# A change to a kernel

A Trainium2 kernel in Tile for eight cores. Each change is traced through the code before it is run; then its result is given, and at the end why.

## The inputs

From the reference program:

~~~python
D_MODEL = 1024
BATCH = 1
SEQ = 1024
DEPTH = 2
GRID_W = 64
CTX_LEN = 256
EPS = 1e-6
Q_BLOCK = 128
ROPE_THETA = 10000.0
F32 = jnp.float32
POOL_WINDOWS = (2, 4, 8, 16)
POOL_GROUP = D_MODEL // 8
POOL_WIDTH = POOL_GROUP * len(POOL_WINDOWS)
DIFF_HEADS = 4
DIFF_HEAD_DIM = 64
DIFF_V_DIM = 2 * DIFF_HEAD_DIM
DIFF_QK_WIDTH = DIFF_HEADS * 2 * DIFF_HEAD_DIM
DIFF_WIDTH = DIFF_HEADS * DIFF_V_DIM
AB_IN_WIDTH = POOL_WIDTH + 2 * DIFF_QK_WIDTH + DIFF_WIDTH
AB_OUT_WIDTH = POOL_WIDTH + DIFF_WIDTH
MLA_HEADS = 16
MLA_NOPE = 64
MLA_ROPE = 32
MLA_QK = MLA_NOPE + MLA_ROPE
MLA_V = 64
MLA_Q_RANK = 384
MLA_KV_RANK = 256
FFN_HIDDEN = -(-(8 * D_MODEL) // (3 * 256)) * 256
N_AB = (DEPTH + 1) // 2
N_MLA = DEPTH // 2
kernel_name = "hybrid_pool_diffattn_mla_prefix_dit"
~~~

The reference program's inputs, by name, type and shape, before any split over the cores:

~~~text
x: bfloat16 [1, 1024, 1024]
c: bfloat16 [1, 1024]
ctx: bfloat16 [1, 256, 1024]
c_ctx: bfloat16 [1024]
mod_w: bfloat16 [2, 1024, 6144]
mod_b: bfloat16 [2, 6144]
norm_mix_g: bfloat16 [2, 1024]
norm_ffn_g: bfloat16 [2, 1024]
ffn_w_gate: bfloat16 [2, 1024, 2816]
ffn_w_up: bfloat16 [2, 1024, 2816]
ffn_w_down: bfloat16 [2, 2816, 1024]
ab_w_in: bfloat16 [1, 1024, 2048]
ab_w_out: bfloat16 [1, 1024, 1024]
pool_w: bfloat16 [1, 4, 128, 128]
pool_scale: bfloat16 [1, 512]
diff_q_norm_g: bfloat16 [1, 64]
diff_k_norm_g: bfloat16 [1, 64]
diff_lam_q1: bfloat16 [1, 64]
diff_lam_k1: bfloat16 [1, 64]
diff_lam_q2: bfloat16 [1, 64]
diff_lam_k2: bfloat16 [1, 64]
diff_subln_g: bfloat16 [1, 128]
mla_w_dq: bfloat16 [1, 1024, 384]
mla_q_lat_g: bfloat16 [1, 384]
mla_w_uq: bfloat16 [1, 384, 1536]
mla_w_dkv: bfloat16 [1, 1024, 288]
mla_kv_lat_g: bfloat16 [1, 256]
mla_w_ukv: bfloat16 [1, 256, 2048]
mla_q_norm_g: bfloat16 [1, 96]
mla_k_norm_g: bfloat16 [1, 96]
mla_w_out: bfloat16 [1, 1024, 1024]
~~~

## The kernel

This version passes the check below. Parts that the changes do not touch are left out, as marked.

~~~python
import numpy as np
import concourse.bass as bass
from concourse import mybir
F32 = mybir.dt.float32
BF = mybir.dt.bfloat16
F16 = mybir.dt.float16
FR = mybir.dt.float32r
AF = mybir.ActivationFunctionType
OP = mybir.AluOpType
AX = mybir.AxisListType
ET = mybir.EngineType
DEBUG = False
DBGN = []
P = 128
EPS = 1e-6
GROUPS = [list(range(8))]
KB = 1024
def input_shard_spec():
    return {}
def _rope_tables(n_freq):
    f = (10000.0 ** (-np.arange(n_freq, dtype=np.float32) / np.float32(n_freq))).astype(np.float32)
    t = np.arange(1024)
    ang = np.concatenate([(t // 64).astype(np.float32)[:, None] * f, (t % 64).astype(np.float32)[:, None] * f], -1)
    n = 2 * n_freq
    out = np.zeros((P, 2, 10, n), np.float32)
    out[:, 0, :2] = 1.0
    out[:, 0, 2:] = np.cos(ang).reshape(8, P, n).transpose(1, 0, 2)
    out[:, 1, 2:] = np.sin(ang).reshape(8, P, n).transpose(1, 0, 2)
    return out
# ... lines 30 to 33 left out
        def full(n):
            m = np.zeros((n, n), np.float32)
            for t in range(n):
                lo, hi = max(t - w // 2, 0), min(t - w // 2 + w, n)
                m[lo:hi, t] = 1.0 / (hi - lo)
                m[t, t] -= 1.0
            return m
# ... lines 41 to 47 left out
_SZ = {F32: 4, FR: 4, BF: 2, F16: 2}
class Arena:
    def __init__(self, pool, lo, hi):
        self.pool, self.lo, self.hi, self.cur = pool, lo, hi, lo
    def t(self, shape, dt, name, bufs=1):
        n = _SZ[dt]
        for s in shape[1:]:
            n *= s
        n = (n + 31) // 32 * 32
        assert self.cur + n * bufs <= self.hi, (name, self.cur, n * bufs, self.hi)
        off = self.cur
        self.cur += n * bufs
        if bufs == 1:
            return self.pool.tile(shape, dt, name=name, tag=name, offset=off, bufs=1)
        return [self.pool.tile(shape, dt, name=f"{name}_{i}", tag=f"{name}_{i}", offset=off + i * n, bufs=1) for i in range(bufs)]
def kernel(tc, ins, outs):
    nc = tc.nc
    V, A, G, T, SY = nc.vector, nc.scalar, nc.gpsimd, nc.tensor, nc.sync
    out = outs[0]
    def dbg(name, ap):
        if DEBUG:
            d = nc.dram_tensor("dbg_" + name, list(ap.shape), ap.dtype if ap.dtype != FR else F32, kind="Internal")
            G.dma_start(out=d[tuple(slice(None) for _ in ap.shape)], in_=ap if ap.dtype != FR else ap.bitcast(F32))
            DBGN.append("dbg_" + name)
    def bc(ap, axis, n):
        u = ap.unsqueeze(axis)
        s = list(u.shape)
        s[axis] = n
        return u.to_broadcast(s)
    def allgather(pairs):
        with tc.collective(replica_groups=GROUPS, shared_outs=[d for d, _ in pairs], sems=1) as cc:
            (rv,) = cc.sems
            for d, s in pairs:
                cc.remote_dma_broadcast_einops(d, s, remote_sem=rv, repeat="R p f -> S p R f")
            cc.wait_inc(rv, 16 * len(pairs), acquire=[d for d, _ in pairs])
    def alltoall(dst, src):
        with tc.collective(replica_groups=GROUPS, shared_outs=[dst], sems=1) as cc:
            (rv,) = cc.sems
            cc.remote_dma_broadcast_einops(dst, src, remote_sem=rv, rearrange="R p S f -> S p R f")
            cc.wait_inc(rv, 16, acquire=[dst])
    def rsqrt(dst, src, scale, tmp):
        A.activation(tmp, src, AF.Ln, bias=epsc[0:src.shape[0], :], scale=scale)
        A.activation(dst, tmp, AF.Exp, scale=-0.5)
    def dep(a, b, sync=True):
        tc.add_manual_dep(a.ins, b.ins.name, mybir.DependencyInfo(
            mybir.DependencyClass.Sync if sync else mybir.DependencyClass.NoSync, mybir.DependencyReason.DATA), reason="order")
# ... lines 94 to 99 left out
    with ExitStack() as es:
        pp = es.enter_context(tc.sbuf_pool(name="pp", bufs=1))
        big = es.enter_context(tc.sbuf_pool(name="big", bufs=1))
        psp = es.enter_context(tc.psum_pool(name="psp", bufs=1))
        def bank(i, shape, dt, name):
            return psp.tile(shape, dt, name=name, tag=f"b{i}", bufs=1)
        NRING, NG = 8, 11
        RING0, WD0, LW0, C0, TOP = 0, 64 * KB, 108 * KB, 137 * KB, 196 * KB
        A.preload_act_table_set("natural_log_exp_and_others")
        ident32 = pp.tile([P, P], F32, name="ident32")
        identb = pp.tile([P, P], BF, name="identb")
        ident16 = pp.tile([P, P], F16, name="ident16")
        onesr = pp.tile([P, P], FR, name="onesr")
        epsc = pp.tile([P, 1], F32, name="epsc")
        rowsA = pp.tile([48, P], BF, name="rowsA")
        rowsB = pp.tile([96, P], BF, name="rowsB")
        SY.dma_start(out=rowsA[0:8, :], in_=ins["c"][0].rearrange("(k p) -> k p", p=P))
        A.dma_start(out=ident32[:], in_=eye_d[:, :])
        A.dma_start(out=rowsA[8:16, :], in_=ins["c_ctx"].rearrange("(k p) -> k p", p=P))
        A.dma_start(out=rowsA[16:32, :], in_=ins["norm_mix_g"].rearrange("l (k p) -> (l k) p", p=P))
        A.dma_start(out=rowsA[32:48, :], in_=ins["norm_ffn_g"].rearrange("l (k p) -> (l k) p", p=P))
        A.dma_start(out=rowsB[:, :], in_=ins["mod_b"].rearrange("l (k p) -> (l k) p", p=P))
# ... lines 122 to 125 left out
        vecA = pp.tile([P, 48], F32, name="vecA")
        vecB = pp.tile([P, 96], F32, name="vecB")
        mv = pp.tile([P, 8, 4], F16, name="mv")
        modl = [pp.tile([P, 48, 2], F32, name=f"mod{l}") for l in range(2)]
        G1 = [pp.tile([P, 8, 2], F32, name=f"G1_{l}") for l in range(2)]
        G2 = [pp.tile([P, 8, 2], F32, name=f"G2_{l}") for l in range(2)]
        neglam = pp.tile([P, 1], F32, name="neglam")
        sublng = pp.tile([P, 1], F32, name="sublng")
        hT = pp.tile([P, 8, 160], F32, name="hT")
        sh1 = pp.tile([P, 8, 2], F16, name="sh1")
        shF = [pp.tile([P, 8, 2], F16, name=f"shF{l}") for l in range(2)]
        brow = pp.tile([2, 672], F16, name="brow")
        brT = [pp.tile([2, 2, 512], F16, name="brT")]
        cbt = [pp.tile([P, 4, 2], F16, name=f"cbt{i}") for i in range(2)]
        msk = pp.tile([2, 160], F32, name="msk")
        lg = pp.tile([5, P], BF, name="lg")
        def wslice(w, lo, n):
            return w[:, bass.ds(lo, n)].rearrange("(k p) f -> p k f", p=P)
# ... lines 144 to 201 left out
        PQ = l0.t([P, 10, 320], F32, "PQ")
        qkn = l0.t([P, 10, 2, 65], F32, "qkn")
        UD = l0.t([P, 10, 2, 64], F16, "UD")
        VA = l0.t([P, 10, 129], F16, "VA")
        QT = l0.t([P, 1280], FR, "QT")
        KT = l0.t([P, 1280], FR, "KT")
# ... lines 208 to 217 left out
        def gated(d):
            if gate[0] is not None:
                dep(d, gate[0])
            if chain[0] is not None:
                dep(d, chain[0], False)
            if chain_on[0]:
                chain[0] = d
            return d
        def warm(n, bk, nm, after=None):
            pj = bank(bk, [P, 4, 128], F32, "warm" + nm)
            for i in range(n):
                w_ = T.matmul(pj[:], ident16[:], bc(ident16[:], 1, 4), start=True, stop=True)
                if after is not None and i == 0:
                    dep(w_, after)
        def mod_mms(pm, wm, parts):
            for hf in range(2):
                for q in range(8 * parts):
                    k, hl = q // parts, q % parts
                    T.matmul(pm[:, hf * 2:hf * 2 + 2], wm[:, k, hf * 128:(hf + 1) * 128], mv[:, k, hl * 2:hl * 2 + 2],
                             start=(q == 0), stop=(q == 8 * parts - 1))
        def rope_tab(i, hf):
            sl = slice(hf * 32, hf * 32 + 32)
            so = slice(32 - hf * 32, 64 - hf * 32)
            V.tensor_tensor(tC[:, :, i, sl], rope0[:, 0], bc(growf[:, i, sl], 1, 10), OP.mult)
            G.tensor_tensor(tS[:, :, i, sl], rope0[:, 1], bc((ngrow if hf == 0 else growf)[:, i, so], 1, 10), OP.mult)
        pj_ = {}
        def proj_mm(t, bk, ks):
            if t not in pj_:
                pj_[t] = bank(bk, [P, 512], F32, f"pj{t}")
            for k in ks:
                st_ = aCc[:, k, t * 128:(t + 1) * 128] if t < 2 else aL[k // 4][:, t - 2, k % 4, :]
                T.matmul(pj_[t][:, 0:320], st_, wall[:, k, :], start=(k == 0), stop=(k == 7))
        def proj_ev(t, eng=None):
            if eng is V:
                return V.tensor_copy(PQ[:, t], pj_[t][:, 0:320])
            return A.activation(PQ[:, t], pj_[t][:, 0:320], AF.Copy)
        def rope_a(g, n):
            s = slice(2 * g, 2 * g + 2)
            sq, t1, t2 = sq_[n % 2], t1_[n % 2], t2_[n % 2]
            A.activation(sq[:], PQ[:, s, 0:128], AF.Square)
            src_ = PQ[:, s, 0:128].rearrange("p t (b d) -> p t b d", b=2)
            G.tensor_tensor(t2[:, :, :, 0:32], src_[:, :, :, 32:64], tS[:, s, :, 0:32], OP.mult)
            G.tensor_tensor(t2[:, :, :, 32:64], src_[:, :, :, 0:32], tS[:, s, :, 32:64], OP.mult)
            V.tensor_tensor(t1[:], PQ[:, s, 0:128], tC[:, s].rearrange("p t b d -> p t (b d)"), OP.mult)
            return V.reduce_sum(ssq[:, s], sq[:].rearrange("p t (b d) -> p t b d", b=2), axis=AX.X)
        def rope_b(g, n):
            s = slice(2 * g, 2 * g + 2)
            t1, t2 = t1_[n % 2], t2_[n % 2]
            rsqrt(ssq[:, s], ssq[:, s], 1.0 / 64, lnq[:, s])
            V.tensor_tensor(t1[:], t1[:], t2[:].rearrange("p t b d -> p t (b d)"), OP.add)
            V.tensor_tensor(qkn[:, s, :, 0:64], t1[:].rearrange("p t (b d) -> p t b d", b=2), bc(ssq[:, s], 3, 64), OP.mult)
        def uv(g):
            s = slice(2 * g, 2 * g + 2)
            G.tensor_copy(VA[:, s, 0:128], PQ[:, s, 192:320])
            G.tensor_copy(UD[:, s], bc(PQ[:, s, 128:192], 2, 2))
        def tr_pair(g, n):
            pt = bank(6 + n % 2, [P, 2, 2, 128], F32, f"ptq{g}")
            for b in range(2):
                for i in range(2):
                    T.transpose(out=pt[0:65, b, i, :], in_=qkn[:, 2 * g + i, b, :], identity=ident32[:])
            A.activation(KT[0:65, g * 256:(g + 1) * 256], pt[0:65, 1].rearrange("p a b -> p (a b)"), AF.Copy)
            if n % 2:
                V.tensor_copy(QT[0:65, g * 256:(g + 1) * 256], pt[0:65, 0].rearrange("p a b -> p (a b)"))
            else:
                A.activation(QT[0:65, g * 256:(g + 1) * 256], pt[0:65, 0].rearrange("p a b -> p (a b)"), AF.Copy)
# ... lines 283 to 396 left out
        PT_ = wdA.t([P, 10, 256], F16, "PT", bufs=2)
# ... lines 398 to 411 left out
        def load_gu(l, c, part=None):
            if part == 1:
                gated(SY.dma_start(out=wu_t[l, c][:], in_=ins["ffn_w_up"][l, :, c * 256:(c + 1) * 256].rearrange("(k p) f -> p k f", p=P)))
                return
            o = RING0 + (c % NRING) * 8 * KB
            g_ = big.tile([P, 8, 256], BF, name=f"wg{l}_{c}", tag=f"wg{l}_{c}", offset=o, bufs=1)
            u_ = big.tile([P, 8, 256], BF, name=f"wu{l}_{c}", tag=f"wu{l}_{c}", offset=o + 4 * KB, bufs=1)
            gated(SY.dma_start(out=g_[:], in_=ins["ffn_w_gate"][l, :, c * 256:(c + 1) * 256].rearrange("(k p) f -> p k f", p=P)))
            if part is None:
                gated(SY.dma_start(out=u_[:], in_=ins["ffn_w_up"][l, :, c * 256:(c + 1) * 256].rearrange("(k p) f -> p k f", p=P)))
            wg_t[l, c], wu_t[l, c] = g_, u_
# ... lines 423 to 430 left out
        def l1_latent_loads():
            gated(SY.dma_start(out=wdkv[:], in_=ins["mla_w_dkv"][0].rearrange("(k p) f -> p k f", p=P)))
            gated(SY.dma_start(out=wdq[:], in_=ins["mla_w_dq"][0].rearrange("(k p) f -> p k f", p=P)))
            gated(SY.dma_start(out=wukv[:], in_=wslice(ins["mla_w_ukv"][0], pid * 256, 256)))
            gated(SY.dma_start(out=wuq[:], in_=wslice(ins["mla_w_uq"][0], pid * 192, 192)))
            gated(SY.dma_start(out=lg[0:2, :], in_=ins["mla_kv_lat_g"][0].rearrange("(k p) -> k p", p=P)))
            gated(SY.dma_start(out=lg[2:5, :], in_=ins["mla_q_lat_g"][0].rearrange("(k p) -> k p", p=P)))
# ... lines 438 to 453 left out
        def mod_blocks(bs):
            if bs[0] == 0:
                anch["pm"] = bank(5, [P, 5, 4], F32, "pmx")
            pm = anch["pm"]
            for b in bs:
                mod_mms(pm[:, b], wmx[:, b], 1)
            if bs[-1] == 4:
                anch["pool"] = V.tensor_copy(msx[:].rearrange("p (b f) -> p b f", b=5), pm[:])
# ... lines 462 to 488 left out
        def nk(u):
            return 2 if u == 0 else 10
        def max_pieces(n, after=None):
# ... lines 492 to 498 left out
                    def f(qi=qi, t=t, c=c, nch=nch):
                        w = min(512, w_all - c * 512)
                        sn = bank(sncnt[0] % 3, [P, 512], F32, f"sn{sncnt[0]}")
                        sncnt[0] += 1
                        T.matmul(sn[:, 0:w], QT[:, t * 128:(t + 1) * 128], KT[:, c * 512:c * 512 + w], start=True, stop=True)
                        mxt = mx_[(2 * n + qi) % 3]
                        r_ = V.reduce_max(mxt[:, c:c + 1], sn[:, 0:w], axis=AX.X)
                        if after is not None:
                            dep(r_, after)
                        if c == nch - 1:
                            V.reduce_max(mn_[n % 3][:, qi, 64:65], mxt[:, 0:nch], axis=AX.X, negate=True)
                    out_.append(f)
            return out_
        def max_tr(n):
            u = units[n]
            pm = bank(6, [P, 2, 128], F32, f"pmn{n}")
            for qi in range(2):
                T.transpose(out=pm[0:65, qi, :], in_=mn_[n % 3][:, qi, :], identity=ident32[:])
            A.activation(QT[64:65, u * 256:(u + 1) * 256], pm[64:65].rearrange("p a b -> p (a b)"), AF.Copy)
        def st_group(n, g):
            u = units[n]
            st = bank(3 + stcnt[0] % 2, [P, 2, 256], F32, f"st{stcnt[0]}")
            stcnt[0] += 1
            for j in range(2):
                i = 2 * g + j
                T.matmul(st[:, j, :], KT[:, i * 128:(i + 1) * 128], QT[:, u * 256:(u + 1) * 256], start=True, stop=True)
            return A.activation(PT_[n % 2][:, 2 * g:2 * g + 2, :], st[:], AF.Exp)
# ... lines 526 to 531 left out
                    def f(qi=qi, i=i):
                        T.matmul(po[:, qi, 0:129], PT_[n % 2][:, i, qi * 128:(qi + 1) * 128], VA[:, i, :], start=(i == 0), stop=(i == nk(u) - 1))
                    out_.append(f)
            def fin():
                V.reciprocal(rc_[n % 2][:].unsqueeze(2), po[:, :, 128:129])
                V.tensor_tensor(on_[n % 2][:], po[:, :, 0:128], bc(rc_[n % 2][:], 2, 128), OP.mult)
            def tr():
                pt = bank(6, [P, 2, 128], F16, f"pto{n}")
                for qi in range(2):
                    T.transpose(out=pt[:, qi, :], in_=on_[n % 2][:, qi, :], identity=ident16[:])
                if u == 0:
                    A.activation(osend[:, :, 128:160], pt[:].rearrange("p t (s f) -> p (t s) f", s=4), AF.Copy)
                else:
                    A.activation(osend[:, 2 * u - 2:2 * u, 0:128], pt[:], AF.Copy)
            return out_, fin, tr
        pw_ = {}
        def wo_mm(ms, ks):
            for m in ms:
                if m // 3 not in pw_:
                    pw_[m // 3] = bank((7, 5, 6)[m // 3], [P, 3, 160], F32, f"pwo{m // 3}")
            for k in ks:
                for m in ms:
                    w_ = T.matmul(pw_[m // 3][:, m % 3, :], wo[:, k, m * 128:(m + 1) * 128], mix[:, k, :], start=(k == 0 and m % 3 == 0),
                                  stop=(k == 7), skip_group_check=True)
            return w_
        cbn = [0]
        def row_bias(nm, bks, nv, col, parts, dst, off):
# ... lines 559 to 562 left out
            def mm(i):
                if i == 0:
                    t[0] = bank(bks[0], [P, 4, 2], F32, "c" + nm)
                w_, j, wd_ = tl[i]
                for k in range(8):
                    T.matmul(t[0][0:wd_, i, 0:nv], w_[:, k, j:j + wd_], col[:, k, 0:nv], start=(k == 0), stop=(k == 7))
                if i == n - 1:
                    full = n if wd_ == 128 else n - 1
                    V.tensor_copy(cb_[:, 0:full, 0:nv], t[0][:, 0:full, 0:nv])
                    if full < n:
                        V.tensor_copy(cb_[0:wd_, full, 0:nv], t[0][0:wd_, full, 0:nv])
            def row():
                pr = bank(bks[1], [2, 512], F32, nm)
                for i, (_, _, wd_) in enumerate(tl):
                    T.matmul(pr[0:nv, i * 128:i * 128 + wd_], cb_[0:wd_, i, 0:nv], ident16[0:wd_, 0:wd_], start=True, stop=True)
                m = (n - 1) * 128 + tl[-1][2]
                V.tensor_copy(dst[:, off:off + m], pr[0:nv, 0:m])
            return [lambda i=i: mm(i) for i in range(n)] + [row]
        brF = {0: brT[0], 1: brT[0][0:1]}
        def ffn_bias(l, c, bks):
            return row_bias(f"pfb{l}_{c}", bks, 2 if l == 0 else 1, shF[l], (wg_t[l, c], wu_t[l, c]), brF[l][:, c], 0)
        def spread(ops, n):
            for _ in range(min(n, len(ops))):
                ops.pop(0)()
        def ffn_tiles(l, NT, ar):
            t = {}
            t["fT"] = ar.t([P, 8, NT], F16, f"fT{l}")
            t["hid"] = ar.t([P, 22, NT], F16, f"hid{l}")
            return t
        wd_t = {}
        stt = {}
        def load_wd(l, b):
            w_ = big.tile([P, 22, 256], BF, name=f"wd{l}_{b}", tag=f"wd{l}_{b}", offset=WD0 + b * 11 * KB, bufs=1)
            for q in range(2):
                gated(SY.dma_start(out=w_[:, q * 11:(q + 1) * 11], in_=ins["ffn_w_down"][l, q * 1408:(q + 1) * 1408, b * 256:(b + 1) * 256].rearrange("(k p) f -> p k f", p=P)))
            wd_t[l, b] = w_
        def ffn(l, NT, ar, tt, residual, started, after_gu, pre_block, after_block):
# ... lines 600 to 614 left out
            def gu_banks(c):
                bg, bu = ((1, 3), (2, 4), (5, 6))[c % 3]
                pgu[c] = (bank(bg, [P, 2, NT], F32, f"pg{l}_{c}"), bank(bu, [P, 2, NT], F32, f"pu{l}_{c}"))
            ORD = [0, 3, 6, 1, 4, 7, 2, 5]
            def gu_k(c, k, src, fin):
                for w_, p_ in zip((wg_t[l, c], wu_t[l, c]), pgu[c]):
                    for i in range(2):
                        T.matmul(p_[:, i, :], w_[:, k, i * 128:(i + 1) * 128], src[:, k, :], start=(k == ORD[0] and i == 0), stop=(fin and k == ORD[7]),
                                 skip_group_check=True)
            def first(k):
                if k == ORD[0]:
                    gu_banks(0)
                T.matmul(pss[:, 0:NT], onesr[:], hsq[:, k], start=(k == ORD[0]), stop=(k == ORD[7]))
                gu_k(0, k, hGf, False)
            LAG = 3
            for n, m in enumerate(ORD):
                residual(m)
                A.activation(hsq[:, m], hT[:, m, 0:NT], AF.Square)
                if n % 2:
                    A.activation(hGf[:, m, 0:128], hT[:, m, 0:128], AF.Copy, scale=Gv[:, m, 0:1])
                else:
                    V.tensor_scalar(hGf[:, m, 0:128], hT[:, m, 0:128], Gv[:, m, 0:1], None, op0=OP.mult)
# ... lines 637 to 643 left out
            for k in ORD:
                gu_k(1, k, hGf, False)
            A.activation(ln[:], pss[:, 0:NT], AF.Ln, bias=epsc[:], scale=1.0 / 1024)
            if nv == 2:
# ... lines 648 to 652 left out
            for c in range(2):
                for gi in range(2):
                    for i in range(2):
                        o = gi * 256 + i * 128
                        T.matmul(pgu[c][gi][:, i, :], brF[l][:, c, o:o + 128], st2[:], start=False, stop=True, skip_group_check=True)
            for n, k in enumerate(ORD):
                V.tensor_tensor(hg[:, k], hT[:, k, 0:NT], rs[:], OP.mult)
# ... lines 660 to 668 left out
            for c in range(NG):
# ... lines 670 to 673 left out
                else:
                    gu_banks(c)
                    g_in, u_in = pgu[c]
                    if c == 2:
                        for k in ORD:
                            gu_k(c, k, fT, True)
                    else:
                        for w_, p_ in ((wg_t[l, c], g_in), (wu_t[l, c], u_in)):
# ... lines 682 to 684 left out
                if c < 3:
                    load_gu(l, NRING + c)
                elif c < 7 and l == 0:
                    load_wd(l, c - 3)
                sg, gu = sg_[c % 2], gu_[c % 2]
# ... lines 690 to 710 left out
        def l1_loads():
# ... lines 712 to 721 left out
            wo1 = st1["wo1"] = big.tile([P, 8, 1024], BF, name="wo1", tag="wo1", offset=LW0, bufs=1)
# ... lines 723 to 733 left out
            G.tensor_tensor(gcol[0:64, :], gcq[:, 0:1], gcq[:, 1:2], OP.mult)
            tCq = cA.t([P, 8, 32], F32, "tCq")
            tSq = cA.t([P, 8, 32], F32, "tSq")
            tCk = cA.t([P, 10, 32], F32, "tCk")
            tSk = cA.t([P, 10, 32], F32, "tSk")
            for hf in range(2):
                a, o_ = hf * 16, 16 - hf * 16
                sl = slice(a, a + 16)
                G.tensor_tensor(tCq[:, :, sl], rope1[:, 0, 2:10], bc(gf[:, 0, 64 + a:80 + a], 1, 8), OP.mult)
                G.tensor_tensor(tCk[:, :, sl], rope1[:, 0], bc(gf[:, 1, 64 + a:80 + a], 1, 10), OP.mult)
                sg0 = ngf[:, 0, o_:o_ + 16] if hf == 0 else gf[:, 0, 64 + o_:80 + o_]
                sg1 = ngf[:, 1, o_:o_ + 16] if hf == 0 else gf[:, 1, 64 + o_:80 + o_]
                G.tensor_tensor(tSq[:, :, sl], rope1[:, 1, 2:10], bc(sg0, 1, 8), OP.mult)
                G.tensor_tensor(tSk[:, :, sl], rope1[:, 1], bc(sg1, 1, 10), OP.mult)
            lgT = cA.t([P, 5], F32, "lgT")
            wukf = cA.t([P, 2, 256], F16, "wukf")
            wuqf = cA.t([P, 3, 192], F16, "wuqf")
            st1.update(gcol=gcol, tCq=tCq, tSq=tSq, tCk=tCk, tSk=tSk, lgT=lgT, wukf=wukf, wuqf=wuqf)
            st1["hG"] = cA.t([P, 8, 160], F16, "hG")
            st1["hsq1"] = [cA.t([P, 160], FR, f"hsq1_{i}") for i in range(8)]
        def l1_lat():
            lgT, wukf, wuqf = st1["lgT"], st1["wukf"], st1["wuqf"]
            plg = bank(7, [P, 512], BF, "plg")
            T.transpose(out=plg[:, 0:5], in_=lg[:, :], identity=identb[0:5, 0:5])
            V.tensor_copy(lgT[:], plg[:, 0:5])
            for i in range(2):
                G.tensor_scalar(st1["wukf"][:, i], wukv[:, i], lgT[:, i:i + 1], None, op0=OP.mult)
            for i in range(3):
                G.tensor_scalar(st1["wuqf"][:, i], wuq[:, i], lgT[:, 2 + i:3 + i], None, op0=OP.mult)
        def l1_down_banks():
            st1["pss"] = bank(0, [P, 512], F32, "pss1")
            st1["pc"] = bank(1, [P, 2, 160], F32, "pc")
            st1["pkr"] = bank(2, [P, 512], F32, "pkr")
            st1["pq"] = bank(3, [P, 3, 128], F32, "pq")
        def l1_scale(ar, m):
            hG, hsq = st1["hG"], st1["hsq1"][m]
            V.tensor_scalar(hG[:, m, 0:128], hT[:, m, 0:128], G1[1][:, m, 0:1], None, op0=OP.mult)
            V.tensor_scalar(hG[:, m, 128:160], hT[:, m, 128:160], G1[1][:, m, 1:2], None, op0=OP.mult)
            A.activation(hsq[:], hT[:, m], AF.Square)
        def l1_down(ar, m):
            hG, hsq = st1["hG"], st1["hsq1"][m]
            if m == 0:
                l1_down_banks()
            T.matmul(st1["pss"][:, 0:160], onesr[:], hsq[:], start=(m == 0), stop=(m == 7))
            for i in range(2):
                T.matmul(st1["pc"][:, i, :], wdkv[:, m, i * 128:(i + 1) * 128], hG[:, m, :], start=(m == 0 and i == 0), stop=False, skip_group_check=True)
            T.matmul(st1["pkr"][0:32, 0:160], wdkv[:, m, 256:288], hG[:, m, :], start=(m == 0), stop=False, skip_group_check=True)
            for i in range(3):
                T.matmul(st1["pq"][:, i, :], wdq[:, m, i * 128:(i + 1) * 128], hG[:, m, 0:128], start=(m == 0 and i == 0), stop=False, skip_group_check=True)
        def after_attn0():
            ar0 = Arena(big, C0, TOP)
# ... lines 785 to 791 left out
            for c in (6, 7):
                load_gu(0, c)
            chain[0], chain_on[0] = None, False
            wo_mm(range(8), range(2, 4))
            spread(bops, 99)
            for g in range(2):
                s = slice(2 * g, 2 * g + 2)
                V.scalar_tensor_tensor(oc[:, s], orecv[:, 4 * g + 1:4 * g + 4:2, :], neglam[:, 0:1], orecv[:, 4 * g:4 * g + 3:2, :], op0=OP.mult, op1=OP.add)
                A.activation(osq[:, s], oc[:, s], AF.Square)
                pss = bank(3 + g, [P, 512], F32, f"psso{g}")
                T.matmul(pss[:, 0:320], onesr[:], osq[:, s].rearrange("p a b -> p (a b)"), start=True, stop=True)
                rsqrt(ors[:, s].rearrange("p a b -> p (a b)"), pss[:, 0:320], 1.0 / 128, oln[:, s].rearrange("p a b -> p (a b)"))
                V.scalar_tensor_tensor(mix[:, 4 + 2 * g:6 + 2 * g, :], oc[:, s], sublng[:, 0:1], ors[:, s], op0=OP.mult, op1=OP.mult)
            warm(6, 2, "d")
            def res(m):
                wo_mm([m], range(4, 8))
                p_ = pw_[m // 3][:, m % 3, :]
                V.scalar_tensor_tensor(hT[:, m, 0:128], p_[:, 0:128], modl[0][:, 16 + m, 0:1], xTo[:, m, 0:128], op0=OP.mult, op1=OP.add)
                V.scalar_tensor_tensor(hT[:, m, 128:160], p_[:, 128:160], modl[0][:, 16 + m, 1:2], xTo[:, m, 128:160], op0=OP.mult, op1=OP.add)
            ffn(0, 160, ar0, f0t, res, l1_loads, l1_lat, l1_scale, l1_down)
        NU = len(units)
        with tc.manual_schedule(engines={ET.PE, ET.Pool}):
# ... lines 814 to 822 left out
            for i in (1, 4, 2, 5):
                mp[i]()
            mq = [f for n in range(1, NU) for f in max_pieces(n)]
            for _ in range(2):
                mq.pop(0)()
            max_tr(0)
            prev = ptr = None
            bops, started = [], []
            for n in range(NU):
                pv, fin, tr = prev if prev else ([], None, None)
                ng = nk(units[n]) // 2
                for g in range(ng):
# ... lines 835 to 837 left out
                    last = g == ng - 1
                    if not mq and not started:
                        started.append(1)
                        bs_ = [ffn_bias(0, 0, (0, 1)), ffn_bias(0, 1, (2, 0)), row_bias("pb0", (1, 2), 2, sh1, (wdkv,), brow, 0),
                               row_bias("pb1", (0, 1), 2, sh1, (wdq,), brow, 288)]
                        for i, b_ in enumerate(bs_):
                            bops += b_[0:2] + (bs_[i - 1][-1:] if i else []) + b_[2:-1]
                        bops += [lambda: None] + bs_[-1][-1:]
                    spread(bops, 3)
                    if (n, g) in ((0, 1), (0, 3), (1, 0)):
                        pool_tiles({1: (0, 1), 3: (2, 3, 4, 5), 0: (6, 7, 8, 9)}[g])
                    if g == min(3, ng - 1) and n + 1 < NU:
                        max_tr(n + 1)
                    if g == min(2, ng - 1) and ptr:
                        ptr()
                    for _ in range(len(pv) if last else min(5, len(pv))):
                        pv.pop(0)()
                    if fin and not pv:
                        fin()
                        fin = None
                    for _ in range(2 if n == 0 else 1):
                        if mq:
                            mq.pop(0)()
                ptr = tr
                prev = pv_pieces(n)
                if n == 1:
# ... lines 864 to 871 left out
            for f in pv:
                f()
            ptr()
            fin()
            tr()
# ... lines 877 to 881 left out
        kv = Arena(big, C0 + 26 * KB, C0 + 38 * KB)
        cq = Arena(big, cA.cur - 7680, TOP)
        lnh = ca.t([P, 160], F32, "lnh")
        std2 = ca.t([2, 160], F16, "std2")
# ... lines 886 to 898 left out
        with tc.manual_schedule(engines={ET.PE}):
# ... lines 900 to 905 left out
            for i in range(2):
                T.matmul(pc[:, i, :], brow[:, i * 128:(i + 1) * 128], std2[:], start=False, stop=True, skip_group_check=True)
            T.matmul(pkr[0:32, 0:160], brow[:, 256:288], std2[:], start=False, stop=True, skip_group_check=True)
            for i in range(3):
                T.matmul(pq[:, i, :], brow[:, 288 + i * 128:416 + i * 128], std2[:, 0:128], start=False, stop=True, skip_group_check=True)
            A.activation(csq[:], pc[:], AF.Square)
            pcs = bank(4, [P, 512], F32, "pcs")
# ... lines 913 to 922 left out
            KN = cb.t([P, 10, 2, 97], F16, "KN")
            QN = cb.t([P, 8, 2, 97], F16, "QN")
            VA1 = kv.t([P, 10, 2, 65], F16, "VA1")
            KT1 = kv.t([P, 2, 1280], F16, "KT1")
            QT1 = kv.t([P, 2, 1024], F16, "QT1")
            mn1 = cq.t([P, 2, 97], F16, "mn1", bufs=3)
            G.memset(KN[:, :, :, 96:97], 1.0)
            G.memset(QN[:, :, :, 96:97], 0.0)
            G.memset(VA1[:, :, :, 64:65], 1.0)
            for m_ in mn1:
                G.memset(m_[:, :, 0:96], 0.0)
            G.memset(KT1[96:128], 0.0)
            G.memset(QT1[96:128], 0.0)
            A.activation(qsq[:], pq[:], AF.Square)
            pqs = bank(5, [P, 512], F32, "pqs")
            for i in range(3):
                T.matmul(pqs[:, 0:128], onesr[:], qsq[:, i], start=(i == 0), stop=(i == 2))
            V.scalar_tensor_tensor(qln[:], pqs[:, 0:128], 1.0 / 384, evar[:, 0:128], op0=OP.mult, op1=OP.add)
            A.activation(qln[:], qln[:], AF.Ln)
            A.activation(qrs[:], qln[:], AF.Exp, scale=-0.5)
            qo = V.tensor_tensor(qown[:], pq[:], bc(qrs[:], 1, 3), OP.mult)
            warm(6, 6, "j")
            with tc.collective(replica_groups=GROUPS, shared_outs=[call[:], krall[:], qall[:]], sems=2) as cc:
                r0, r1 = cc.sems
                cc.remote_dma_broadcast_einops(call[:], cown[:].rearrange("p a b -> p (a b)"), remote_sem=r0, repeat="R p f -> S p R f")
                cc.remote_dma_broadcast_einops(krall[:], krown[:], remote_sem=r0, repeat="R p f -> S p R f")
                cc.remote_dma_broadcast_einops(qall[:], qown[:].rearrange("p a b -> p (a b)"), remote_sem=r1, repeat="R p f -> S p R f")
                cc.wait_inc(r0, 32, acquire=[call[:], krall[:]])
                cc.wait_inc(r1, 16, acquire=[qall[:]])
        dbg("call", call[:])
        dbg("qall", qall[:])
        wukf, wuqf, gcol, tCq, tSq, tCk, tSk = (st1[n] for n in ("wukf", "wuqf", "gcol", "tCq", "tSq", "tCk", "tSk"))
        cv = call[:].rearrange("p r (i f) -> p r i f", i=2)
        cctx = ca.t([P, 2, 8, 32], F16, "cctx")
        krctx = ca.t([32, 8, 32], F16, "krctx")
        def ctile(t, c):
            if t < 2:
                return cctx[:, c].rearrange("p r f -> p (r f)")[:, t * 128:(t + 1) * 128]
            return cv[:, t - 2, c, 0:128]
        def krtile(t):
            if t < 2:
                return krctx[:].rearrange("p r f -> p (r f)")[:, t * 128:(t + 1) * 128]
            return krall[:, t - 2, 0:128]
        krt = ca.t([P, 10, 32], F32, "krt")
        krs = ca.t([P, 10, 32], F32, "krs")
        ssr = ca.t([P, 10], F32, "ssr")
        kr1 = ca.t([P, 10, 32], F32, "kr1")
        kr2 = ca.t([P, 10, 32], F32, "kr2")
        ssk = ca.t([P, 10, 2], F32, "ssk")
        lnk = ca.t([P, 10, 2], F32, "lnk")
        ksq_ = ca.t([P, 2, 2, 64], F32, "ksq", bufs=3)
        qs2_ = cq.t([P, 2, 2, 96], F32, "qs2", bufs=2)
        qr_ = cq.t([P, 2, 2, 32], F32, "qr", bufs=2)
        qt_ = cq.t([P, 2, 2, 2, 32], F32, "qt", bufs=2)
        ssQ = cq.t([P, 8, 2], F32, "ssQ")
        lnQ = cq.t([P, 8, 2], F32, "lnQ")
        pkv, ptk, pq4, ptq = {}, {}, {}, {}
        def k_mm(g, n):
            pk = bank(n, [P, 2, 256], F32, f"pk{g}")
            for i in range(2):
                t = 2 * g + i
                for c in range(2):
                    T.matmul(pk[:, i, :], ctile(t, c), wukf[:, c, :], start=(c == 0), stop=(c == 1))
            pkv[g] = pk[:].rearrange("p t (h d) -> p t h d", h=2)
        def k_sq(g, n):
            A.activation(ksq_[n % 3][:], pkv[g][:, :, :, 0:64], AF.Square)
            V.reduce_sum(ssk[:, 2 * g:2 * g + 2], ksq_[n % 3][:], axis=AX.X)
        def k_va(g):
            A.activation(VA1[:, 2 * g:2 * g + 2, :, 0:64], pkv[g][:, :, :, 64:128], AF.Copy)
        def k_n(g):
            s = slice(2 * g, 2 * g + 2)
            V.tensor_tensor(KN[:, s, :, 0:64], pkv[g][:, :, :, 0:64], bc(ssk[:, s], 3, 64), OP.mult)
        def k_tr(g, n):
            ptk[g] = bank(6 - n % 2, [P, 4, 128], F16, f"ptk{g}")
            for i in range(2):
                for h in range(2):
                    T.transpose(out=ptk[g][0:97, h * 2 + i, :], in_=KN[:, 2 * g + i, h, :], identity=ident16[:])
        def k_ev(g, eng):
            dst, src = KT1[0:97, :, g * 256:(g + 1) * 256], ptk[g][0:97].rearrange("p (h t) f -> p h (t f)", h=2)
            if eng is V:
                V.tensor_scalar(dst, src, gcol[:, 0:1], None, op0=OP.mult)
            else:
                A.activation(dst, src, AF.Copy, scale=gcol[:, 0:1])
        qv = qall[:].rearrange("p r (i f) -> p r i f", i=3)
        def q_mm(g, bk):
            pq2 = bank(bk, [P, 2, 256], F32, f"pq2{g}")
            for i in range(2):
                for c in range(3):
                    T.matmul(pq2[:, i, 0:192], qv[:, 2 * g + i, c, :], wuqf[:, c, :], start=(c == 0), stop=(c == 2))
            pq4[g] = pq2[:, :, 0:192].rearrange("p t (h d) -> p t h d", h=2)
        def q_sq(g):
            s = slice(2 * g, 2 * g + 2)
            qs2, qr, qt = qs2_[g % 2], qr_[g % 2], qt_[g % 2]
            A.activation(qr[:], pq4[g][:, :, :, 64:96], AF.Copy)
            qg = A.activation(qs2[:], pq4[g], AF.Square)
            st1.setdefault("qgate", qg)
            G.tensor_tensor(qt[:, 0], qr[:], bc(tCq[:, s], 2, 2), OP.mult)
            G.tensor_tensor(qt[:, 1, :, :, 0:16], qr[:, :, :, 16:32], bc(tSq[:, s, 0:16], 2, 2), OP.mult)
            G.tensor_tensor(qt[:, 1, :, :, 16:32], qr[:, :, :, 0:16], bc(tSq[:, s, 16:32], 2, 2), OP.mult)
            G.tensor_tensor(qt[:, 0], qt[:, 0], qt[:, 1], OP.add)
        def q_red(g):
            s = slice(2 * g, 2 * g + 2)
            V.reduce_sum(ssQ[:, s], qs2_[g % 2][:], axis=AX.X)
            rsqrt(ssQ[:, s], ssQ[:, s], 1.0 / 96, lnQ[:, s])
        def q_n(g):
            s = slice(2 * g, 2 * g + 2)
            V.tensor_tensor(QN[:, s, :, 0:64], pq4[g][:, :, :, 0:64], bc(ssQ[:, s], 3, 64), OP.mult)
            V.tensor_tensor(QN[:, s, :, 64:96], qt_[g % 2][:, 0], bc(ssQ[:, s], 3, 32), OP.mult)
        def q_tr(g):
            pt = bank(6, [P, 4, 128], F16, f"ptq1{g}")
            for i in range(2):
                for h in range(2):
                    T.transpose(out=pt[0:97, h * 2 + i, :], in_=QN[:, 2 * g + i, h, :], identity=ident16[:])
            A.activation(QT1[0:97, :, g * 256:(g + 1) * 256], pt[0:97].rearrange("p (h t) f -> p h (t f)", h=2), AF.Copy)
        def q_rest(g):
            q_mm(g, 7)
            q_sq(g)
            q_red(g)
            q_n(g)
        with tc.manual_schedule(engines={ET.PE, ET.Activation, ET.DVE, ET.Pool}):
            warm(9, 4, "k", qo)
            A.activation(krctx[:], krall[:, :, 128:160], AF.Copy)
            V.tensor_copy(cctx[:], cv[:, :, :, 128:160].rearrange("p r i f -> p i r f"))
            pk2 = bank(5, [P, 10, 32], F32, "pk2")
            k_mm(1, 0)
            for t in [2, 3, 4, 5, 6, 7, 8, 9, 0, 1]:
                T.matmul(pk2[:, t, :], krtile(t), ident16[0:32, 0:32], start=True, stop=True)
            k_mm(2, 1)
            k_mm(3, 2)
            k_mm(4, 3)
            k_mm(0, 4)
            q_mm(0, 7)
            warm(5, 6, "l")
            k_sq(1, 0)
            A.activation(krs[:], pk2[:], AF.Square)
            A.activation(krt[:], pk2[:], AF.Copy)
            V.reduce_sum(ssr[:], krs[:], axis=AX.X)
            G.tensor_tensor(kr2[:, :, 0:16], krt[:, :, 16:32], tSk[:, :, 0:16], OP.mult)
            G.tensor_tensor(kr2[:, :, 16:32], krt[:, :, 0:16], tSk[:, :, 16:32], OP.mult)
# ... lines 1062 to 1080 left out
            for n, g in enumerate(order):
                k_tr(g, n)
                k_ev(g, V if n in (1, 4) else A)
                if n == 2:
                    warm(1, 0, "m")
                    q_tr(0)
                if n in (0, 1):
                    k_va((2, 3)[n])
                warm(1, 0, f"n{n}")
            k_va(4)
            k_va(0)
# ... lines 1092 to 1099 left out
        at = Arena(big, C0, C0 + 20 * KB)
        osend1 = at.t([P, 8, 128], F16, "osend1")
        orecv1 = at.t([P, 8, 128], F16, "orecv1")
        PT1 = at.t([P, 10, 2, 128], F16, "PT1", bufs=2)
        mx1 = at.t([P, 2, 3], F32, "mx1", bufs=3)
        on1 = at.t([P, 2, 64], F16, "on1", bufs=2)
        rc1 = at.t([P, 2], F32, "rc1", bufs=2)
        cnt = [0, 0]
        def mx_pieces(t):
            out_ = []
            for h in range(2):
                for c in range(2):
                    def f(h=h, c=c):
                        sn = bank(cnt[0] % 3, [P, 512], F32, f"s1n{cnt[0]}")
                        cnt[0] += 1
                        T.matmul(sn[:], QT1[:, h, t * 128:(t + 1) * 128], KT1[:, h, c * 512:(c + 1) * 512], start=True, stop=True)
                        V.reduce_max(mx1[t % 3][:, h, c:c + 1], sn[:], axis=AX.X)
                    out_.append(f)
            def f2():
                sn = bank(cnt[0] % 3, [P, 2, 256], F32, f"s1n{cnt[0]}")
                cnt[0] += 1
                for h in range(2):
                    T.matmul(sn[:, h, :], QT1[:, h, t * 128:(t + 1) * 128], KT1[:, h, 1024:1280], start=True, stop=True)
                V.reduce_max(mx1[t % 3][:, :, 2:3], sn[:], axis=AX.X)
                V.reduce_max(mn1[t % 3][:, :, 96:97], mx1[t % 3][:], axis=AX.X, negate=True)
            out_.append(f2)
            return out_
        def mx_tr(t):
            pm = bank(6, [P, 2, 128], F16, f"p1mn{t}")
            for h in range(2):
                T.transpose(out=pm[0:97, h, :], in_=mn1[t % 3][:, h, :], identity=ident16[:])
            A.activation(QT1[96:97, :, t * 128:(t + 1) * 128], pm[96:97], AF.Copy)
        def st1_group(t, g):
            st = bank(3 + cnt[1] % 2, [P, 2, 2, 128], F32, f"s1t{cnt[1]}")
            cnt[1] += 1
            for j in range(2):
                for h in range(2):
                    i = 2 * g + j
                    T.matmul(st[:, j, h, :], KT1[:, h, i * 128:(i + 1) * 128], QT1[:, h, t * 128:(t + 1) * 128], start=True, stop=True)
            A.activation(PT1[t % 2][:, 2 * g:2 * g + 2], st[:], AF.Exp)
        def pv1_pieces(t):
            po = bank(5, [P, 2, 256], F32, f"p1o{t}")
            out_ = []
            for h in range(2):
                for i in range(10):
                    def f(h=h, i=i):
                        T.matmul(po[:, h, 0:65], PT1[t % 2][:, i, h, :], VA1[:, i, h, :], start=(i == 0), stop=(i == 9))
                    out_.append(f)
            def fin():
                V.reciprocal(rc1[t % 2][:].unsqueeze(2), po[:, :, 64:65])
                for h in range(2):
                    A.activation(on1[t % 2][:, h], po[:, h, 0:64], AF.Copy, scale=rc1[t % 2][:, h:h + 1])
            def tr():
                pt = bank(7, [P, 128], F16, f"p1to{t}")
                T.transpose(out=pt[:], in_=on1[t % 2][:].rearrange("p h d -> p (h d)"), identity=ident16[:])
                A.activation(osend1[:, t, :], pt[:], AF.Copy)
            return out_, fin, tr
        fo = {}
        def finish_block(ar, m):
# ... lines 1159 to 1164 left out
            if gi == 3:
                A.activation(f_[:, hs], po[:, hs], AF.Copy)
            elif h == 1:
                A.activation(f_[:], po[:], AF.Copy)
            if h == 1:
                allgather([(fr[:], f_[:])])
            if m == 4:
                dep(store(0), stt[4])
            elif h == 1 and m > 1:
                store(gi)
        def store(g):
            return SY.dma_start(out=out[0, :, g * 256:g * 256 + 256].rearrange("(r p) f -> p r f", p=P), in_=fo[g][2][:])
        def after_attn1():
            ar1 = Arena(big, C0 + 4 * KB, TOP)
            f1t = ffn_tiles(1, 128, ar1)
            spread(bops1, 99)
            warm(2, 2, "a")
            def res(m):
                p_ = bank((6, 5, 7)[m // 3], [P, 128], F32, f"pw1{m}")
                for k in range(8):
                    T.matmul(p_[:], st1["wo1"][:, k, m * 128:(m + 1) * 128], orecv1[:, k, :], start=(k == 0), stop=(k == 7))
                V.scalar_tensor_tensor(hT[:, m, 0:128], p_[:], modl[1][:, 16 + m, 0:1], hT[:, m, 0:128], op0=OP.mult, op1=OP.add)
            ffn(1, 128, ar1, f1t, res, lambda: None, lambda: None, lambda ar, m: None, finish_block)
        with tc.manual_schedule(engines={ET.PE}):
            for n, f in enumerate(mx_pieces(0)):
                f()
                if n == 2:
                    q_rest(1)
            bops1 = []
            mq = [f for t in range(1, 8) for f in mx_pieces(t)]
            for _ in range(2):
                mq.pop(0)()
            mx_tr(0)
            prev = ptr = None
            for t in range(8):
                pv, fin, tr = prev if prev else ([], None, None)
                for g in range(5):
                    st1_group(t, g)
                    if (t, g) in ((0, 1), (1, 2), (2, 3)):
                        q_tr(t + 1)
                    if (t, g) in ((0, 3), (1, 4)):
                        q_rest(t + 2)
                    if (t, g) == (6, 1):
                        b0_, b1_ = ffn_bias(1, 0, (0, 1)), ffn_bias(1, 1, (2, 0))
                        bops1 += b0_[:-1] + b1_[0:1] + b0_[-1:] + b1_[1:]
                    spread(bops1, 1)
                    if g == 3 and t + 1 < 8:
                        mx_tr(t + 1)
                    if g == 2 and ptr:
                        ptr()
                    for _ in range(min(5, len(pv))):
                        pv.pop(0)()
                    if fin and not pv:
                        fin()
                        fin = None
                    for _ in range(2 if t == 0 else 1):
                        if mq:
                            mq.pop(0)()
                ptr = tr
                prev = pv1_pieces(t)
            pv, fin, tr = prev
            ptr()
            for f in pv:
                f()
            fin()
            tr()
            alltoall(orecv1[:], osend1[:])
            after_attn1()
        dbg("orecv1", orecv1[:])
~~~

## The check

Each version is built for the chip and then run in the instruction-level simulator with its race detector on. The run must end, and the outputs must be finite and agree with the reference within bounds. A version can fail by a data race, a semaphore race, a deadlock, NaN or inf, wrong values, a read of memory that it has not written, or a refusal by the build. The simulator fills memory that was never written with NaN and refuses most reads of bytes that still belong to an earlier tile. Tile gives a tile its slot at its first write; tiles of one tag take their slots in the order in which the code first writes them, while other ready work may be reordered; a deadlock over slots is found when the kernel is built.

## Change 1, to the kernel above

~~~diff
--- before.py
+++ after.py
@@ -941,7 +941,7 @@
             A.activation(qln[:], qln[:], AF.Ln)
             A.activation(qrs[:], qln[:], AF.Exp, scale=-0.5)
             qo = V.tensor_tensor(qown[:], pq[:], bc(qrs[:], 1, 3), OP.mult)
-            warm(6, 6, "j")
+            warm(5, 6, "j")
             with tc.collective(replica_groups=GROUPS, shared_outs=[call[:], krall[:], qall[:]], sems=2) as cc:
                 r0, r1 = cc.sems
                 cc.remote_dma_broadcast_einops(call[:], cown[:].rearrange("p a b -> p (a b)"), remote_sem=r0, repeat="R p f -> S p R f")
@@ -972,7 +972,8 @@
         lnk = ca.t([P, 10, 2], F32, "lnk")
         ksq_ = ca.t([P, 2, 2, 64], F32, "ksq", bufs=3)
         qs2_ = cq.t([P, 2, 2, 96], F32, "qs2", bufs=2)
-        qr_ = cq.t([P, 2, 2, 32], F32, "qr", bufs=2)
+        qb_ = cq.t([P, 2, 2, 96], F32, "qb", bufs=2)
+        lm = [None, None]
         qt_ = cq.t([P, 2, 2, 2, 32], F32, "qt", bufs=2)
         ssQ = cq.t([P, 8, 2], F32, "ssQ")
         lnQ = cq.t([P, 8, 2], F32, "lnQ")
@@ -1012,22 +1013,25 @@
             pq4[g] = pq2[:, :, 0:192].rearrange("p t (h d) -> p t h d", h=2)
         def q_sq(g):
             s = slice(2 * g, 2 * g + 2)
-            qs2, qr, qt = qs2_[g % 2], qr_[g % 2], qt_[g % 2]
-            A.activation(qr[:], pq4[g][:, :, :, 64:96], AF.Copy)
+            qs2, qb, qt = qs2_[g % 2], qb_[g % 2], qt_[g % 2]
+            A.activation(qb[:], pq4[g], AF.Copy)
             qg = A.activation(qs2[:], pq4[g], AF.Square)
             st1.setdefault("qgate", qg)
-            G.tensor_tensor(qt[:, 0], qr[:], bc(tCq[:, s], 2, 2), OP.mult)
-            G.tensor_tensor(qt[:, 1, :, :, 0:16], qr[:, :, :, 16:32], bc(tSq[:, s, 0:16], 2, 2), OP.mult)
-            G.tensor_tensor(qt[:, 1, :, :, 16:32], qr[:, :, :, 0:16], bc(tSq[:, s, 16:32], 2, 2), OP.mult)
+            G.tensor_tensor(qt[:, 0], qb[:, :, :, 64:96], bc(tCq[:, s], 2, 2), OP.mult)
+            G.tensor_tensor(qt[:, 1, :, :, 0:16], qb[:, :, :, 80:96], bc(tSq[:, s, 0:16], 2, 2), OP.mult)
+            G.tensor_tensor(qt[:, 1, :, :, 16:32], qb[:, :, :, 64:80], bc(tSq[:, s, 16:32], 2, 2), OP.mult)
             G.tensor_tensor(qt[:, 0], qt[:, 0], qt[:, 1], OP.add)
         def q_red(g):
             s = slice(2 * g, 2 * g + 2)
-            V.reduce_sum(ssQ[:, s], qs2_[g % 2][:], axis=AX.X)
+            r_ = V.reduce_sum(ssQ[:, s], qs2_[g % 2][:], axis=AX.X)
+            if lm[1] is not None:
+                dep(r_, lm[1], False)
             rsqrt(ssQ[:, s], ssQ[:, s], 1.0 / 96, lnQ[:, s])
         def q_n(g):
             s = slice(2 * g, 2 * g + 2)
-            V.tensor_tensor(QN[:, s, :, 0:64], pq4[g][:, :, :, 0:64], bc(ssQ[:, s], 3, 64), OP.mult)
-            V.tensor_tensor(QN[:, s, :, 64:96], qt_[g % 2][:, 0], bc(ssQ[:, s], 3, 32), OP.mult)
+            e = V if g == 0 else G
+            e.tensor_tensor(QN[:, s, :, 0:64], qb_[g % 2][:, :, :, 0:64], bc(ssQ[:, s], 3, 64), OP.mult)
+            e.tensor_tensor(QN[:, s, :, 64:96], qt_[g % 2][:, 0], bc(ssQ[:, s], 3, 32), OP.mult)
         def q_tr(g):
             pt = bank(6, [P, 4, 128], F16, f"ptq1{g}")
             for i in range(2):
@@ -1040,7 +1044,7 @@
             q_red(g)
             q_n(g)
         with tc.manual_schedule(engines={ET.PE, ET.Activation, ET.DVE, ET.Pool}):
-            warm(9, 4, "k", qo)
+            warm(6, 4, "k", qo)
             A.activation(krctx[:], krall[:, :, 128:160], AF.Copy)
             V.tensor_copy(cctx[:], cv[:, :, :, 128:160].rearrange("p r i f -> p i r f"))
             pk2 = bank(5, [P, 10, 32], F32, "pk2")
@@ -1113,7 +1117,10 @@
                         sn = bank(cnt[0] % 3, [P, 512], F32, f"s1n{cnt[0]}")
                         cnt[0] += 1
                         T.matmul(sn[:], QT1[:, h, t * 128:(t + 1) * 128], KT1[:, h, c * 512:(c + 1) * 512], start=True, stop=True)
-                        V.reduce_max(mx1[t % 3][:, h, c:c + 1], sn[:], axis=AX.X)
+                        r_ = V.reduce_max(mx1[t % 3][:, h, c:c + 1], sn[:], axis=AX.X)
+                        if lm[0] is not None:
+                            dep(r_, lm[0], False)
+                            lm[0] = None
                     out_.append(f)
             def f2():
                 sn = bank(cnt[0] % 3, [P, 2, 256], F32, f"s1n{cnt[0]}")
@@ -1121,7 +1128,7 @@
                 for h in range(2):
                     T.matmul(sn[:, h, :], QT1[:, h, t * 128:(t + 1) * 128], KT1[:, h, 1024:1280], start=True, stop=True)
                 V.reduce_max(mx1[t % 3][:, :, 2:3], sn[:], axis=AX.X)
-                V.reduce_max(mn1[t % 3][:, :, 96:97], mx1[t % 3][:], axis=AX.X, negate=True)
+                lm[0] = lm[1] = V.reduce_max(mn1[t % 3][:, :, 96:97], mx1[t % 3][:], axis=AX.X, negate=True)
             out_.append(f2)
             return out_
         def mx_tr(t):
@@ -1188,22 +1195,21 @@
         with tc.manual_schedule(engines={ET.PE}):
             for n, f in enumerate(mx_pieces(0)):
                 f()
-                if n == 2:
-                    q_rest(1)
             bops1 = []
             mq = [f for t in range(1, 8) for f in mx_pieces(t)]
-            for _ in range(2):
+            for _ in range(3):
                 mq.pop(0)()
+            q_rest(1)
             mx_tr(0)
             prev = ptr = None
             for t in range(8):
                 pv, fin, tr = prev if prev else ([], None, None)
                 for g in range(5):
                     st1_group(t, g)
-                    if (t, g) in ((0, 1), (1, 2), (2, 3)):
-                        q_tr(t + 1)
-                    if (t, g) in ((0, 3), (1, 4)):
-                        q_rest(t + 2)
+                    if (t, g) in ((0, 4), (2, 1), (4, 1)):
+                        q_tr(1 + t // 2)
+                    if (t, g) in ((1, 3), (3, 3)):
+                        q_rest(2 + t // 2)
                     if (t, g) == (6, 1):
                         b0_, b1_ = ffn_bias(1, 0, (0, 1)), ffn_bias(1, 1, (2, 0))
                         bops1 += b0_[:-1] + b1_[0:1] + b0_[-1:] + b1_[1:]
@@ -1217,15 +1223,14 @@
                     if fin and not pv:
                         fin()
                         fin = None
-                    for _ in range(2 if t == 0 else 1):
-                        if mq:
-                            mq.pop(0)()
+                    if mq:
+                        mq.pop(0)()
                 ptr = tr
                 prev = pv1_pieces(t)
             pv, fin, tr = prev
-            ptr()
             for f in pv:
                 f()
+            ptr()
             fin()
             tr()
             alltoall(orecv1[:], osend1[:])
~~~

### Trace

1. The hunks, in order.
- `warm(5, 6, "j")` and `warm(6, 4, "k", qo)`: fewer dummy matmuls, banks 6 and 4.
- `qr_` (two tiles of [P,2,2,32] F32) becomes `qb_` (two of [P,2,2,96] F32) in arena `cq`; `lm = [None, None]` is new.
- `q_sq`: copies all 96 columns from PSUM to `qb`; the Pool products read columns 64:96 of it.
- `q_red`: a no-sync edge to `lm[1]`.
- `q_n`: reads `qb_` instead of PSUM, on Pool for g > 0.
- `mx_pieces`: `lm[0]`, `lm[1]` hold the closing reduce of a tile; the next first reduce gets an edge.
- Last loop: three pieces popped up front instead of two; `q_rest(1)` after them; `q_tr` moved to (0,4), (2,1), (4,1); `q_rest` to (1,3), (3,3); one piece per group at every t.
- Tail: `ptr()` after the remaining `pv` pieces.

2. The warm counts. Each `warm` takes one bank tile and writes it with `start=True, stop=True`; nobody reads the result. With n of 5 and 6, `i == 0` still attaches the `qo` edge. No data depends on the count. Closed.

3. Space for `qb_`. One `qr` was 2*2*32*4 = 512 B, two are 1024 B. One `qb` is 2*2*96*4 = 1536 B, two are 3072 B. Growth is 2048 B. The arena starts at `cA.cur - 7680`, whose value depends on lines left out (`l1_loads`), so the total cannot be formed; growth is small.

4. Are the new operands legal and written? `A.activation(qb[:], pq4[g], AF.Copy)` writes [P,2,2,96] from the same view that the Square already reads. Then `qb[..., 64:96]`, `80:96` and `64:80` correspond to old `qr` 0:32, 16:32 and 0:16. In `q_n`, Pool reads `qb_` and `ssQ`, both SBUF, and writes `QN`, SBUF. The Trainium skill's PSUM page says GpSimd cannot touch PSUM, and the switch to `qb_` is what keeps that rule. For g = 0 the engine is `V`. The `qb_[g % 2]` slot is reused by g and g+2: `q_rest(2)` at (1,3) comes after `q_n(0)`, and `q_rest(3)` at (3,3) after `q_n(1)`, with Tile tracking the write after read. Closed by the order of those calls.

5. Could the new edges form a cycle? `dep(a, b)` makes a follow b. `lm[0]` is always the closing reduce of tile t, created before the first reduce of tile t+1; then it is cleared. `q_red(1)` follows `lm[1]`, created earlier in the code: after `mx_pieces(0)` and three pieces of tile 1, `lm[1]` is tile 0's closing reduce. For g = 0, `q_red` runs before any piece, so `lm[1]` is None. Every edge points backwards in code order. No cycle from these.

6. The max pieces against `mx_tr`. `mx_pieces(t)` gives 4 closures f plus f2 = 5. `mq` holds tiles 1 to 7, 35 pieces; indices 0..4 are tile 1, 5..9 tile 2, and so on. Before the pop of group (t, g), the count already popped is 3 + 5t + g. `mx_tr(t+1)` at g = 3 needs 5(t+1); it finds 3 + 5t + 3 = 5t + 6. At t = 0 that is 6 against 5, at t = 3 it is 21 against 20, at t = 6 it is capped at 35 against 35. The negated maxima are there in time.

7. The max pieces against `q_tr`. Who writes the QT1 columns before they are read? `q_tr(g)` writes `QT1[0:97, :, g * 256:(g + 1) * 256]`, which covers tiles 2g and 2g+1. A piece of tile t reads `QT1[:, h, t * 128:(t + 1) * 128]`. So tile 2g must not be touched before `q_tr(g)`; its first piece has index 5(2g − 1).
- g = 2: index 15. Pops reach 15 at 3 + 5t + g' = 15, which is (2,2). `q_tr(2)` is called at (2,1), earlier. Good.
- g = 3: index 25, popped at (4,2). `q_tr(3)` is at (4,1). Good.
- g = 1: index 5, popped where 3 + g' = 5, which is (0,2). `q_tr(1)` is called at (0,4).

8. The g = 1 case by hand. Up front: indices 0, 1, 2 (tile 1). (0,0): index 3. (0,1): index 4, the f2 of tile 1. (0,2): index 5, the h = 0, c = 0 piece of tile 2, with `QT1[:, 0, 256:384]` as stationary operand. (0,3): index 6, again tile 2. (0,4): `q_tr(1)` is called only now. In the old loop, two pieces went up front and two per group, so index 5 was popped at the end of (0,1), after `q_tr(1)` at the head of that same group. The count therefore agrees with the passing code and disagrees only with the new placement.

9. Does anything else write columns 256:512 on partitions 0..95? The other printed writers are `G.memset(QT1[96:128], 0.0)`, covering partitions 96..127 only; `q_tr(0)`, `q_tr(2)` and `q_tr(3)`, covering columns 0:256 and 512:1024; and `mx_tr`, covering partition 96 only. Lines 1062 to 1080 and 1092 to 1099 are left out; no printed line points to a group-1 write there, and the printed code still calls `q_tr(1)` in this loop.

10. Could the scheduler move the read behind the write? The loop sits in `tc.manual_schedule(engines={ET.PE})`, so PE keeps the code order: the matmul of index 5 precedes the transposes of `q_tr(1)`. Tile would treat the later ACT copy into QT1 as a write after that read, which holds the copy back rather than the matmul. The stationary operand for partitions 0..95 therefore has no data from QT1; `kv` lies inside the C0 region, so the bytes are never written or are left from earlier tiles.

11. The tail. `ptr()` is the output transpose of tile 6, using `on1[0]` and bank 7; the remaining `pv` pieces write bank 5 for tile 7; `fin` writes `on1[1]`. Swapping the first two changes no data. On bank 7, `pq2` of `q_rest(2)` at (1,3) comes before the first real `ptr` at (2,2), and `q_rest(3)` at (3,3) follows `ptr` at (3,2). Closed.

12. Weighing. The arena total is possible but small and unseen; the Pool move and the edges close. The read in step 8 happens on every schedule: two matmuls, at (0,2) and (0,3), read QT1 columns 256:384 before their only printed writer. It is met at the matmul itself, before any resulting NaN or wrong maximum could reach an output. The forecast is a refused read of QT1 bytes never written for this tile.

Verdict before the run: it reads memory that it has not written, or goes out of bounds (chance of passing: 4 in 100).

### Result

The version deadlocked.

~~~text
concourse.bass_interp.DeadlockException: Deadlock detected!
Tile s1n39_3134 (needed by I-3135, InstMatmult from kernel.py::1129) is waiting for a slot of tag 'b0' of pool 'psp' (bufs=1); all of that tag's slots are held by cpfb1_0_3120.
Tile wg1_8_3563 (needed by I-3565, InstDMACopy from kernel.py::419) is waiting for a slot of tag 'wg1_8' (without tag= or offset=, a tile's tag is its name) of pool 'big' (bufs=1); live tiles on the bytes of that tag's free slots: wg1_0_2502.
Tile wu1_8_3564 (needed by I-3566, InstDMACopy from kernel.py::421) is waiting for a slot of tag 'wu1_8' (without tag= or offset=, a tile's tag is its name) of pool 'big' (bufs=1); live tiles on the bytes of that tag's free slots: wu1_0_2503.
Tile wg1_9_3572 (needed by I-3574, InstDMACopy from kernel.py::419) is waiting for a slot of tag 'wg1_9' (without tag= or offset=, a tile's tag is its name) of pool 'big' (bufs=1); live tiles on the bytes of that tag's free slots: wg1_1_2506.
Tile wu1_9_3573 (needed by I-3575, InstDMACopy from kernel.py::421) is waiting for a slot of tag 'wu1_9' (without tag= or offset=, a tile's tag is its name) of pool 'big' (bufs=1); live tiles on the bytes of that tag's free slots: wu1_1_2507.
Tile wg1_10_3615 (needed by I-3617, InstDMACopy from kernel.py::419) is waiting for a slot of tag 'wg1_10' (without tag= or offset=, a tile's tag is its name) of pool 'big' (bufs=1); live tiles on the bytes of that tag's free slots: wg1_2_2510.
Tile wu1_10_3616 (needed by I-3618, InstDMACopy from kernel.py::421) is waiting for a slot of tag 'wu1_10' (without tag= or offset=, a tile's tag is its name) of pool 'big' (bufs=1); live tiles on the bytes of that tag's free slots: wu1_2_2511.
If the tiles on a line above must be live at the same time, raise bufs= for their tag or give some of them another tag.
If tiles on the same bytes must be live at the same time, give one of them other bytes, for example with offset= or a larger ring window.
[cut]
~~~

## Trying a fix

The printed part of the message, which is cut at its end, says that `s1n39` waits for tag `b0`, held by `cpfb1_0`. Tile 0 uses counts 0 to 4, so count 39 is index 34, the last piece of `mq`; 39 % 3 is bank 0. Three pops up front and one per group put index 34 at (6,1). There `spread(bops1, 1)` has just written `cpfb1_0`, whose copy out follows its remaining pieces, later in PE order. The old pops ended at (5,2); the change to one pop per group set this off. The bias must start after the last pop: (6,2) supplies that and keeps the new pace. The `wg1`/`wu1` lines are later loads behind the stopped work. Trace step 8 holds too: `q_tr(1)` must precede index 5, popped at the end of (0,2), so it moves to that group's head. The other `q_tr` places are early enough.

~~~diff
--- before.py
+++ after.py
@@ -1207,9 +1207,9 @@
                 for g in range(5):
                     st1_group(t, g)
-                    if (t, g) in ((0, 4), (2, 1), (4, 1)):
+                    if (t, g) in ((0, 2), (2, 1), (4, 1)):
                         q_tr(1 + t // 2)
                     if (t, g) in ((1, 3), (3, 3)):
                         q_rest(2 + t // 2)
-                    if (t, g) == (6, 1):
+                    if (t, g) == (6, 2):
                         b0_, b1_ = ffn_bias(1, 0, (0, 1)), ffn_bias(1, 1, (2, 0))
                         bops1 += b0_[:-1] + b1_[0:1] + b0_[-1:] + b1_[1:]
~~~

At (6,2) `mq` is empty, so no score tile asks for banks 0 to 2 while the bias tiles are open. Eight bias pieces should run in the loop and `spread(bops1, 99)` finishes the rest before `warm` takes bank 2. `q_tr(1)` at (0,2) follows `q_rest(1)` and waits only for earlier PE work; bank 6 passes on to `mx_tr(1)` at (0,3). The arena assert was passed. What remains is a hidden slot or race fault around the left-out lines. Chance of passing: 84 in 100.

The patched version passed the check.

The run confirms that starting the bias at (6, 2) removes the cycle; the patched version was not run on a chip. The move of `q_tr(1)` was not tested alone. "waits only for earlier PE work" is false: it also waits for `q_n(1)` on Pool, whose inputs come from Activation and Pool, with the DVE sum behind `ssQ`. The bias starts one group later. The fixed index could be mended with a guard on `mq`, as in layer 0.

## Why change 1 failed

Two orders met: a tile of a tag cannot take the only slot before the earlier tile's last use, a rule that the message prints, and `manual_schedule(engines={ET.PE})` keeps the remaining bias matmuls, which that last use (the copy on DVE) needs, behind the newcomer's matmul. Before the change, an empty `mq` protected the fixed start of the bias. For `q_tr(1)` the rule is the check's: bytes must be written before the matmul that reads them; the old placement kept that order.

On a chip. The build stops while the instructions are being ordered, so no program exists and nothing reaches a chip.

The trace in hindsight. Step 6 already held the numbers, but tested only whether the maxima arrive before `mx_tr`. No step asked who shares banks 0 to 2 with the `bank(cnt[0] % 3, ...)` tiles, so the unchanged line `if (t, g) == (6, 1)` was never visited. Slower popping was taken to affect only data readiness. The layer-0 loop prints the guard that the later loop lacks: `if not mq and not started`.

Step 12 ranked a run-time read first, though a slot deadlock is found at build, before any read. The order found in step 8 agrees on a recount, but the build stopped before it could show, and no run tested it alone; the patched version does not have it. Step 2 has a slip that decides nothing: only `warm(6, 4, "k", qo)` passes `after`, so `warm(5, 6, "j")` attaches no `qo` edge.

To carry over. When a change slows or moves a queue of pieces that allocate rotating PSUM banks, compute the group that takes each piece, the last one above all, and check that no multi-step tile on the same bank tag is still open there, with matmuls that its last use needs later in the fixed PE order.
